# A change to a kernel

A Trainium2 kernel in Tile for eight cores. Each change is traced through the code before it is run; then its result is given, and at the end why.

## The inputs

From the reference program:

~~~python
D_MODEL = 1024
BATCH = 1
SEQ = 1024
DEPTH = 2
N_HEADS = 16
N_KV_HEADS = 4
HEAD_DIM = 64
GROUP = N_HEADS // N_KV_HEADS
ATTN_WIDTH = N_HEADS * HEAD_DIM
KV_WIDTH = N_KV_HEADS * HEAD_DIM
WINDOW = 128
BLOCK = 128
ATTN_IN = 2 * ATTN_WIDTH + 2 * KV_WIDTH
POOL_WIDTH = D_MODEL
POOL_WINDOWS = (2, 4, 8, 16)
N_POOL_GROUPS = len(POOL_WINDOWS)
POOL_GC = POOL_WIDTH // N_POOL_GROUPS
POOL_IN = 2 * POOL_WIDTH
N_MIXERS = 2
N_A = (DEPTH + 1) // 2
N_B = DEPTH // 2
EPS = 1e-6
DEPTH_2 = 1
GRID_W = 64
N_META = 16
NA_HEADS = 8
NA_HEAD_DIM = 64
NA_WIDTH = NA_HEADS * NA_HEAD_DIM
NA_WIN_H = 8
NA_WIN_W = 16
HG_HEADS = 4
HG_DK = 128
HG_DV = 128
HG_KDIM = HG_HEADS * HG_DK
HG_VDIM = HG_HEADS * HG_DV
HG_CHUNK = 16
D_FF = 4 * D_MODEL
IN_SPLIT = (NA_WIDTH, NA_WIDTH, NA_WIDTH,
            HG_KDIM, HG_KDIM, HG_KDIM, HG_VDIM, HG_VDIM,
            D_MODEL, D_MODEL)
IN_COLS = sum(IN_SPLIT)
_drawn_inputs = setup_float32
def setup_float32(seed=0):
    out = dict(first_inputs(seed))
    for name, value in second_inputs(seed + 1).items():
        if name != "x":
            out[name + "_2"] = value
    return out
def setup_float32(seed=0):
    import zlib
    import numpy as np
    out = dict(_drawn_inputs(seed))
    spreads = {}
    factors = {'attn_sinks': 8.0, 'hg_norm_2': 3.246, 'na_rpb_2': 8.0, 'hg_lb_logits_2': 3.477}
    for name, (base, spread) in spreads.items():
        noise = np.random.default_rng([zlib.crc32(name.encode()), seed]).standard_normal(out[name].shape)
        drawn = base * np.exp(spread * noise) if base else spread * noise
        out[name] = __import__('jax').numpy.asarray(drawn.astype(out[name].dtype))
    for name, factor in factors.items():
        out[name] = (out[name] * factor).astype(out[name].dtype)
    return out
def setup_inputs():
    return {k: jnp.asarray(v).astype(jnp.bfloat16) for k, v in setup_float32(0).items()}
~~~

## The kernel

This version passes the check below. Parts that the changes do not touch are left out, as marked.

~~~python
import ml_dtypes
import numpy as np
import concourse.bass as bass
import concourse.tile as tile
from concourse import mybir
from concourse.kernels.custom_comms.mesh import (
    tile_mesh_allgather_device,
    tile_mesh_alltoall_device,
)
from concourse.kernels.custom_comms.operand import get_peer_info
from concourse.libnrt import (
    TRN2_NUM_CORES_PER_NODE,
    PhysicalAddress,
    logical_to_physical_core_id,
)
BF = mybir.dt.bfloat16
F32 = mybir.dt.float32
U16 = mybir.dt.uint16
ACT = mybir.ActivationFunctionType
ALU = mybir.AluOpType
AX = mybir.AxisListType
G = [list(range(8))]
EPS = 1e-6
NEG = -1e30
NRING = 10
T2 = 17
T4 = 9
LEVELS = (1, 2, 4, 8, 16, 32, 64)
def input_shard_spec():
    return {}
# ... lines 31 to 44 left out
    halo = np.zeros((8, 128, 4, 16), np.float32)
# ... lines 46 to 80 left out
    par = np.zeros((8, 128, 2), np.float32)
# ... lines 82 to 85 left out
def kernel(tc, ins, outs):
    nc = tc.nc
    v, s, pe, gp, sy = nc.vector, nc.scalar, nc.tensor, nc.gpsimd, nc.sync
    C = {k: nc.inline_tensor(a, name="cst_" + k) for k, a in _consts().items()}
    pid = nc.partition_id()
    lo, hi = slice(0, 64), slice(64, 128)
    import contextlib
    with contextlib.ExitStack() as ctx:
        P = lambda name, bufs: ctx.enter_context(tc.sbuf_pool(name=name, bufs=bufs))
# ... lines 95 to 97 left out
        sp = P("small", 3)
        psum = ctx.enter_context(tc.psum_pool(name="psum", bufs=6))
        psumt = ctx.enter_context(tc.psum_pool(name="psumt", bufs=2))
        dpool = ctx.enter_context(tc.tile_pool(name="dram", bufs=1, space=bass.MemoryType.DRAM))
        ctx.enter_context(nc.allow_non_contiguous_dma(reason="per-core columns and small tables"))
        ctx.enter_context(tc.manual_schedule())
        def mm_bank():
            return psum.tile([128, 512], F32, name="mm", tag="mm")
        def tr_bank():
            return psumt.tile([128, 1024], BF, name="tr", tag="tr")
        def t2(name, shape=(128, 8, 128), dt=BF):
            return ap.tile(list(shape), dt, name=name, tag="t2", bufs=T2)
        def t4(name, shape=(128, 1024), dt=F32):
            return ap.tile(list(shape), dt, name=name, tag="t4", bufs=T4)
        def wtile():
            return wp.tile([128, 8, 512], BF, name="w", tag="w")
        def kpn(src, p=128):
            return src.rearrange("(k p) n -> p k n", p=p)
        def wload(src, c0, n=512):
            t = wtile()
            sy.dma_start(out=t[:, :, :n], in_=kpn(src[:, c0 : c0 + n]))
            return t
        X = ins["x"][0]
# ... lines 121 to 123 left out
        zeros = cp.tile([128, 128], BF, name="zeros")
        v.memset(zeros[:], 0.0)
        def keep_warm(n):
            b = mm_bank()
            for _ in range(n):
                pe.matmul(b[:].rearrange("p (a n) -> p a n", a=4), zeros[:], zeros[:, None, :].to_broadcast([128, 4, 128]), start=True, stop=True, skip_group_check=True)
        mhalf = cp.tile([128, 4], F32, name="mhalf")
        gp.memset(mhalf[:], -0.5)
        warm = cp.tile([128, 4], F32, name="warm")
        s.activation(warm[:], mhalf[:], ACT.Tanh)
        ident = cp.tile([128, 128], BF, name="ident")
        s.dma_start(out=ident[:], in_=C["ident"][:])
        rows = cp.tile([44, 128], BF, name="rows")
        s.dma_start(out=rows[0:16], in_=ins["norm_g"][:].rearrange("i (k p) -> (i k) p", p=128))
        zt = ap.tile([23, 64], BF, name="zt")
        gp.memset(zt[:], 0.0)
        s.dma_start(out=zt[4:19, 17:48], in_=ins["na_rpb_2"][0, bass.ds(pid, 1)].rearrange("o a b -> (o a) b"))
        swa = cp.tile([128, 512], BF, name="swa")
# ... lines 142 to 145 left out
        parity = cp.tile([128, 2], F32, name="parity")
        s.dma_start(out=parity[:], in_=C["par"][bass.ds(pid, 1)].rearrange("o p n -> (o p) n"))
        CT = dpool.tile([3, 16, 23, 32], BF, name="CT")
        def row_load(i, vec):
            n = 4 if i == 5 else 8
            sy.dma_start(out=rows[8 * i : 8 * i + n], in_=vec.rearrange("(k p) -> k p", p=128))
        W1 = ins["attn_w_in"][0]
        W2 = ins["pool_w_in"][0]
        WI = ins["w_in_2"][0]
        w_q = [wload(W1, 0)]
        w_kv = wload(W1, 1024)
        sink = cp.tile([128, 16], BF, name="sink")
        sy.dma_start(out=sink[:], in_=ins["attn_sinks"][0:1, :].partition_broadcast(128).rearrange("p o n -> p (o n)"))
        w_q.append(wload(W1, 512))
        row_load(2, ins["pool_scale"][0])
        row_load(3, ins["norm_mix_2"][0])
        w_z = [wload(W1, 1536), wload(W1, 2048)]
        row_load(4, ins["norm_mlp_2"][0])
        row_load(5, ins["hg_norm_2"][0])
        w_o1 = [wload(ins["attn_w_out"][0], 0), wload(ins["attn_w_out"][0], 512)]
        bands = cp.tile([128, 4, 128], BF, name="bands")
        sy.dma_start(out=bands[:], in_=C["bands"][bass.ds(pid, 1)].rearrange("o p g n -> (o p) g n"))
        halo = cp.tile([128, 4, 16], BF, name="halo")
        sy.dma_start(out=halo[:], in_=C["halo"][bass.ds(pid, 1)].rearrange("o p g n -> (o p) g n"))
        w_u = [wload(W2, 0), wload(W2, 512)]
        meta = t2("meta", (16, 1024))
        sy.dma_start(out=meta[:], in_=ins["meta_tokens_2"][:])
        lbl = ap.tile([128, 2], BF, name="lbl")
# ... lines 174 to 181 left out
        fg = cp.tile([128, 1024], BF, name="fg")
        sy.dma_start(out=fg[:], in_=ins["final_g"][:].partition_broadcast(128))
        w_o2 = [wload(ins["pool_w_out"][0], 0), wload(ins["pool_w_out"][0], 512)]
        nab = cp.tile([128, 6, 384], BF, name="nab")
        def bias_rows(hh):
            for rl in range(8):
                d0 = 4 + rl - 4 * hh
                gp.dma_start(
                    out=nab[rl * 16 : rl * 16 + 16, hh * 3 : hh * 3 + 3, :].rearrange("p c (a b) -> p c a b", a=12),
                    in_=CT[:, :, d0 : d0 + 12, :].rearrange("c p a b -> p c a b"),
                )
        gT = cp.tile([128, 44], F32, name="gT")
        gcol = {}
        def put_gcol(r0, r1, names):
            tb = tr_bank()
            pe.transpose(tb[:, 0:r1], rows[0:r1], ident[0:r1, 0:r1])
            v.tensor_copy(gT[:, r0:r1], tb[:, r0:r1])
            for i, name in enumerate(names):
                gcol[name] = gT[:, r0 + 8 * i : r0 + 8 * i + (4 if name == "hg" else 8)]
        def sq(parts, n=128, eng="s"):
            ss = sp.tile([128, 2], F32, name="ss", tag="ss", bufs=4)
            for i, a in enumerate(parts):
                junk = sp.tile([128, 1024], BF, name="junk", tag="junk", bufs=1)
                w = a.shape[-1]
                if eng == "s":
                    s.activation(junk[:n, 0:w], a, ACT.Square, scale=1.0 / 32, accum_out=ss[:n, i : i + 1])
                else:
                    v.scalar_tensor_tensor(junk[:n, 0:w], a, 1.0 / 1024, a, ALU.mult, ALU.mult, accum_out=ss[:n, i : i + 1])
            return ss
        def rstd(ss, n=128, parts=2):
            if parts == 1:
                v.tensor_scalar(ss[:n, 0:1], ss[:n, 0:1], EPS, None, ALU.add)
            else:
                v.tensor_scalar(ss[:n, 0:1], ss[:n, 0:1], ss[:n, 1:2], EPS, ALU.add, ALU.add)
            if parts == 3:
                v.tensor_tensor(ss[:n, 0:1], ss[:n, 0:1], ss[:n, 2:3], ALU.add)
            r = sp.tile([128, 1], F32, name="r", tag="r", bufs=4)
            gp.tensor_tensor(r[:n], ss[:n, 0:1], mhalf[:n, 0:1], ALU.pow)
            return r
        halves = [slice(0, 512), slice(512, 1024)]
        def to_T(src, r, gname, out3, n=128, split=True):
            h = scaled(src, r, n, split)
            transposed(h, gname, out3, n)
        def scaled(src, r, n=128, split=True):
            h = sp.tile([128, 1024], BF, name="h", tag="h", bufs=2)
            v.tensor_scalar(h[:n, halves[0]], src[:, halves[0]], r[:n], None, ALU.mult)
            if split:
                s.activation(h[:n, halves[1]], src[:, halves[1]], ACT.Copy, scale=r[:n])
            else:
                v.tensor_scalar(h[:n, halves[1]], src[:, halves[1]], r[:n], None, ALU.mult)
            return h
        def transposed(h, gname, out3, n=128):
            tbs = [tr_bank(), tr_bank()]
            for k in range(8):
                pe.transpose(tbs[k // 4][:, (k % 4) * n : (k % 4) * n + n], h[:n, k * 128 : (k + 1) * 128], ident[:n, :n])
            for i in range(2 if n < 128 else 1):
                v.tensor_tensor(
                    out3[:, 4 * i : 4 * i + 4], tbs[i][:, 0 : 4 * n].rearrange("p (k n) -> p k n", k=4),
                    gcol[gname][:, 4 * i : 4 * i + 4, None].to_broadcast([128, 4, n]), ALU.mult,
                )
            if n == 128:
                for k in range(4):
                    s.activation(out3[:, 4 + k], tbs[1][:, k * n : k * n + n], ACT.Copy, scale=gcol[gname][:, 4 + k : 5 + k])
        def silu2(dst, src, n=512):
            th = sp.tile([128, 512], F32, name="th", tag="th", bufs=2)
            s.activation(th[:, :n], src, ACT.Tanh, scale=0.5)
            v.scalar_tensor_tensor(dst, th[:, :n], 1.0, src, ALU.add, ALU.mult)
        hT = t4("hT", (128, 8, 256), BF)
        def square(src, dst):
            junk = sp.tile([128, 1024], BF, name="junk", tag="junk", bufs=1)
            s.activation(junk[:, 0 : src.shape[-1]], src, ACT.Square, scale=1.0 / 32, accum_out=dst)
        def sq2(x):
            ss = sp.tile([128, 2], F32, name="ss", tag="ss", bufs=4)
            square(x[:, halves[0]], ss[:, 0:1])
            junk2 = sp.tile([128, 512], F32, name="junk2", tag="th", bufs=2)
            v.scalar_tensor_tensor(junk2[:], x[:, halves[1]], 1.0 / 1024, x[:, halves[1]], ALU.mult, ALU.mult, accum_out=ss[:, 1:2])
            return ss
        ss_own = sq2(x_own)
# ... lines 260 to 262 left out
        for cv in range(3):
            zs = zt[:]
            s.dma_start(
                out=CT[cv].rearrange("c d b -> d c b"),
                in_=bass.AP(zs.tensor, zs.offset + 1 + 8 * cv, [list(zs.ap[0]), [1, 16], [1, 32]]),
            )
        keep_warm(22)
        put_gcol(0, 16, ["n0", "n1"])
        to_T(x_own[:], r_own, "n0", hT[:, :, 128:256], split=False)
        to_T(x_prev[:], r_prev, "n0", hT[:, :, 0:128], split=False)
        bias_rows(0)
        qT, szT, yT = t2("qT"), t2("szT"), t2("yT")
        flat = lambda t: t.rearrange("p j n -> p (j n)")
        def proj_T(w, hx):
            b = mm_bank()
            for j in range(4):
                for k in range(8):
                    pe.matmul(b[:, j * 128 : j * 128 + 128], w[:, k, j * 128 : j * 128 + 128], hx[:, k, :], start=k == 0, stop=k == 7)
            return b
        hO = hT[:, :, 128:256]
        def q_evac(c, b):
            s.activation(flat(qT[:, 4 * c : 4 * c + 4, :]), b[:], ACT.Copy, scale=0.125)
        nsink = cp.tile([128, 16], F32, name="nsink")
        v.tensor_scalar(nsink[:], sink[:], -1.0, None, ALU.mult)
        st = {}
        def att_m(u):
            c, two = divmod(u, 2)
            ll = slice(64 * two, 64 * two + 64)
            nm = sp.tile([128, 4], F32, name="nm", tag="nm")
            hs = nsink[:].rearrange("p (c j t) -> p c t j", c=2, t=2)[:, c, two]
            banks = []
            for jp in range(2):
                sb_ = mm_bank()
                pe.matmul(sb_[:], ident[:], swa[:], start=True, stop=False, skip_group_check=True)
                for ji in range(2):
                    j = 2 * jp + ji
                    pe.matmul(
                        sb_[:, ji * 256 : ji * 256 + 256], qT[ll, 4 * c + j, :], kTs[c][ll, j // 2, :],
                        start=False, stop=True, skip_group_check=True,
                    )
                v.tensor_reduce(nm[:, 2 * jp : 2 * jp + 2], sb_[:].rearrange("p (t n) -> p t n", t=2), AX.X, ALU.max, negate=True)
                banks.append(sb_)
            v.tensor_tensor(nm[:], nm[:], hs, ALU.min)
            es = sp.tile([128, 4], F32, name="es", tag="es")
            v.tensor_tensor(es[:], nm[:], hs, ALU.subtract)
            st[u] = banks, nm, es
        def att_e(u):
            banks, nm, es = st[u]
            pr = sp.tile([128, 4, 256], BF, name="pr", tag="pr", bufs=2)
            den = sp.tile([128, 4], F32, name="den", tag="den")
            for i in range(4):
                s.activation(pr[:, i], banks[i // 2][:, (i % 2) * 256 : (i % 2) * 256 + 256], ACT.Exp, bias=nm[:, i : i + 1], accum_out=den[:, i : i + 1])
            s.activation(es[:], es[:], ACT.Exp)
            st[u] = pr, den, es
        def att_n(u):
            pr, den, es = st[u]
            v.tensor_tensor(den[:], den[:], es[:], ALU.add)
            rd = sp.tile([128, 4], F32, name="rd", tag="rd")
            v.reciprocal(rd[:], den[:])
            for j in range(4):
                v.tensor_scalar(pr[:, j], pr[:, j], rd[:, j : j + 1], None, ALU.mult)
        def att_t(u):
            pr = st[u][0]
            tb = tr_bank()
            for j in range(4):
                for b in range(2):
                    pe.transpose(tb[:, (2 * j + b) * 128 : (2 * j + b) * 128 + 128], pr[:, j, b * 128 : b * 128 + 128], ident[:])
            pts = sp.tile([128, 1024], BF, name="pts", tag="pts", bufs=2)
            v.tensor_copy(pts[:], tb[:])
            st[u] = pts
        def att_o(u):
            c, two = divmod(u, 2)
            pts = st[u]
            if two == 0:
                st["ob"] = mm_bank()
            ob = st["ob"]
            for j in range(4):
                kv = (4 * c + j) // 2
                for b in range(2):
                    o = (2 * j + b) * 128
                    pe.matmul(
                        ob[64 * two : 64 * two + 64, j * 128 : j * 128 + 128], vt[:, b, kv * 64 : kv * 64 + 64], pts[:, o : o + 128],
                        start=b == 0, stop=b == 1, skip_group_check=True,
                    )
        def att_y(c):
            v.scalar_tensor_tensor(flat(yT[:, 4 * c : 4 * c + 4, :]), st["ob"][:], 0.5, flat(szT[:, 4 * c : 4 * c + 4, :]), ALU.mult, ALU.mult)
        qb = proj_T(w_q[0], hO)
        kTs = [ap.tile([128, 2, 256], BF, name=f"kT{i}", tag="t2", bufs=T2) for i in range(2)]
        for c in range(2):
            kb = mm_bank()
            for k in range(8):
                pe.matmul(kb[:, 0:256], w_kv[:, k, c * 128 : c * 128 + 128], hT[:, k, :], start=k == 0, stop=k == 7)
            cpy = (s.copy, v.tensor_copy)[c]
            for par, src in enumerate((lo, hi)):
                cpy(kTs[c][lo, par], kb[src, 0:256])
                cpy(kTs[c][hi, par], kb[src, 0:256])
        q_evac(0, qb)
        att_m(0)
        att_m(1)
        qb = proj_T(w_q[1], hO)
        att_e(0)
        att_n(0)
        v.tensor_scalar(flat(qT[:, 4:8, :]), qb[:], 0.125, None, ALU.mult)
        att_t(0)
        att_e(1)
        att_m(2)
        att_n(1)
        att_m(3)
        vt = t2("vt", (128, 2, 256))
        vb = mm_bank()
        for b in range(2):
            for k in range(8):
                pe.matmul(vb[:, b * 256 : b * 256 + 256], hT[:, k, b * 128 : b * 128 + 128], w_kv[:, k, 256:512], start=k == 0, stop=k == 7)
        v.tensor_copy(vt[:].rearrange("p c n -> p (c n)"), vb[:])
        att_o(0)
        att_e(2)
        att_t(1)
        zb0 = proj_T(w_z[0], hO)
        att_e(3)
        att_o(1)
        att_n(2)
        silu2(flat(szT[:, 0:4, :]), zb0[:])
        att_t(2)
        zb1 = proj_T(w_z[1], hO)
        att_y(0)
        att_n(3)
        att_o(2)
        silu2(flat(szT[:, 4:8, :]), zb1[:])
        put_gcol(16, 44, ["ps", "nx", "nm", "hg"])
        PC = [(0, slice(0, 512)), (1, slice(512, 768)), (1, slice(768, 1024))]
        def cols_mm(xT, w, ks, banks, i):
            n, cs = PC[i]
            o = slice(cs.start - 512 * n, cs.stop - 512 * n)
            for k in ks:
                pe.matmul(banks[i][:, o], xT[:, k, :], w[n][:, k, o], start=k == 0, stop=k == 7)
            return i, cs, banks[i][:, o]
        def first_half(xT, w):
            banks = [mm_bank() for _ in PC]
            for i in range(3):
                cols_mm(xT, w, range(4), banks, i)
            return banks
        def second_half(xT, w, banks):
            for i in range(3):
                yield cols_mm(xT, w, range(4, 8), banks, i)
        att_t(3)
        x1_banks = [mm_bank() for _ in PC]
        cols_mm(yT, w_o1, range(4), x1_banks, 0)
        att_o(3)
        att_y(1)
        for i in (1, 2):
            cols_mm(yT, w_o1, range(4), x1_banks, i)
        x1 = t4("x1")
        ss_x1 = sp.tile([128, 4], F32, name="ss_x1", tag="ss1")
        for i, cs, b in second_half(yT, w_o1, x1_banks):
            v.tensor_tensor(x1[:, cs], b, x_own[:, cs], ALU.add)
            square(x1[:, cs], ss_x1[:, i : i + 1])
        keep_warm(12)
        h1T = t2("h1T")
        to_T(x1[:], rstd(ss_x1, parts=3), "n1", h1T[:])
        h_meta = scaled(meta[:], rstd(sq([meta[:]], n=16), n=16, parts=1), 16, split=False)
        lb = ap.tile([128, 4], F32, name="lb")
        v.tensor_tensor(lb[:, 3:4], lbl[:, 1:2], lbl[:, 0:1], ALU.subtract)
        v.tensor_scalar(lb[:, 3:4], lb[:, 3:4], 80.0, None, ALU.min)
        s.activation(lb[:, 3:4], lb[:, 3:4], ACT.Exp)
        v.tensor_scalar(lb[:, 1:2], lb[:, 3:4], 1.0, None, ALU.add)
        v.reciprocal(lb[:, 0:1], lb[:, 1:2])
        v.tensor_scalar(lb[:, 1:2], lb[:, 0:1], lb[:, 3:4], 0.5, ALU.mult, ALU.mult)
        v.tensor_tensor(lb[:, 2:3], lb[:, 0:1], lb[:, 1:2], ALU.add)
        v.tensor_scalar(lb[:, 3:4], lb[:, 1:2], -1.0, None, ALU.mult)
        u = t2("u", (128, 1024))
        for n in range(2):
            b = mm_bank()
            for k in range(8):
                pe.matmul(b[:], h1T[:, k, :], w_u[n][:, k, :], start=k == 0, stop=k == 7)
            (s.copy, v.tensor_copy)[n](u[:, halves[n]], b[:])
        amT = ap.tile([128, 8, 16], BF, name="amT")
        uh = t2("uh", (128, 1024))
        with tc.collective(replica_groups=G, shared_outs=[uh[:]], sems=1) as cc:
            cc.remote_dma_broadcast_einops(uh[:], u[112:128, :], remote_sem=cc.sems[0], repeat="R p f -> S (R p) f")
            halo_trig = cc.last_trigger
            cc.wait_inc(cc.sems[0], 16, acquire=[uh[:]])
        def after(d, trigger):
            tc.add_manual_dep(
                d.ins, trigger.ins.name,
                mybir.DependencyInfo(mybir.DependencyClass.Sync, mybir.DependencyReason.DATA),
                reason="the gather goes first",
            )
        wtp = ap.tile([128, 8, 768], BF, name="wtp", tag="t12", bufs=1)
        for dst, src, n in (
            (128, 2048, 64), (192, 2560, 64),
            (256, 1536, 64), (320, 1024, 64),
            (0, 0, 64), (64, 512, 64),
        ):
            d = sy.dma_start(out=wtp[:, :, dst : dst + n], in_=kpn(WI[:, bass.ds(pid * 64 + src, n)]))
            after(d, halo_trig)
        sy.dma_start(out=wtp[:, :, 384:512], in_=kpn(WI[:, bass.ds((pid // 2) * 128 + 3072, 128)]))
# ... lines 459 to 464 left out
        jrev = cp.tile([128, 128], BF, name="jrev")
        sy.dma_start(out=jrev[:], in_=C["jrev"][:])
        lvl = cp.tile([128, 11, 32], U16, name="lvl")
        sy.dma_start(out=lvl[:], in_=C["lvl"][:])
        nfg = cp.tile([128, 1024], BF, name="nfg")
        sy.dma_start(out=nfg[:], in_=ins["norm_final_2"][:].partition_broadcast(128))
        bias_rows(1)
        szs = t2("szs")
        pT = t2("pT")
        for c in range(2):
            spz = t2("spz", (128, 4, 128))
            zb = proj_T(w_pz[c], h1T)
            if c == 0:
                pb, hb = [mm_bank(), mm_bank()], mm_bank()
                pb4 = [t[:].rearrange("p (c n) -> p c n", c=4) for t in pb]
                hb8 = hb[:, 0:128].rearrange("p (c n) -> p c n", c=8)
                for ct in range(8):
                    pe.matmul(pb4[ct // 4][:, ct % 4, :], u[:, ct * 128 : ct * 128 + 128], bands[:, ct // 2, :], start=True, stop=True)
                s.copy(pT[:, 0:4, 16:], pb4[0][:, :, 16:])
                v.tensor_copy(pT[:, 4:8, 16:], pb4[1][:, :, 16:])
                hh16 = sp.tile([128, 8, 16], F32, name="hh16", tag="hh16", bufs=1)
                v.tensor_copy(hh16[:, 0:4], pb4[0][:, :, 0:16])
                v.tensor_copy(hh16[:, 4:8], pb4[1][:, :, 0:16])
                transposed(h_meta, "nx", amT[:], 16)
            silu2(flat(spz[:]), zb[:])
            gp_ps = gcol["ps"][:, 4 * c : 4 * c + 4, None].to_broadcast([128, 4, 128])
            v.tensor_tensor(szs[:, 4 * c : 4 * c + 4], spz[:], gp_ps, ALU.mult)
        for ct in range(8):
            pe.matmul(hb8[:, ct], uh[:, ct * 128 : ct * 128 + 128], halo[:, ct // 2, :], start=True, stop=True)
        v.tensor_tensor(pT[:, :, 0:16], hb8, hh16[:], ALU.add)
        y2T = t2("y2T")
        for c in range(2):
            b = mm_bank()
            for j in range(4):
                g, m = (4 * c + j) // 2, (4 * c + j) % 2
                for k in range(2):
                    pe.matmul(b[:, j * 128 : j * 128 + 128], w_mix[:, 2 * g + k, m * 128 : m * 128 + 128], pT[:, 2 * g + k, :], start=k == 0, stop=k == 1)
            v.scalar_tensor_tensor(flat(y2T[:, 4 * c : 4 * c + 4, :]), b[:], 0.5, flat(szs[:, 4 * c : 4 * c + 4, :]), ALU.mult, ALU.mult)
        x2_banks = [mm_bank() for _ in PC]
        x2, y2 = t4("x2"), t4("y2")
        ss1 = sp.tile([128, 4], F32, name="ss1", tag="ss1")
        ss2 = sp.tile([128, 4], F32, name="ss2", tag="ss2")
        for i in range(3):
            _, cs, b = cols_mm(y2T, w_o2, range(8), x2_banks, i)
            v.tensor_tensor(x2[:, cs], b, x1[:, cs], ALU.add)
            v.tensor_tensor(y2[:, cs], x2[:, cs], fg[:, cs], ALU.mult)
            square(x2[:, cs], ss1[:, i : i + 1])
            square(y2[:, cs], ss2[:, i : i + 1])
        keep_warm(13)
        v.tensor_scalar(ss1[:, 0:1], ss1[:, 0:1], ss1[:, 1:2], EPS, ALU.add, ALU.add)
        v.tensor_tensor(ss2[:, 0:1], ss2[:, 0:1], ss2[:, 1:2], ALU.add)
        v.tensor_tensor(ss1[:, 0:1], ss1[:, 0:1], ss1[:, 2:3], ALU.add)
        v.tensor_scalar(ss2[:, 0:1], ss1[:, 0:1], EPS, ss2[:, 0:1], ALU.mult, ALU.add)
        v.tensor_tensor(ss2[:, 0:1], ss2[:, 0:1], ss2[:, 2:3], ALU.add)
        ra = sp.tile([128, 1], F32, name="ra", tag="ra")
        gp.tensor_tensor(ra[:], ss2[:, 0:1], mhalf[:, 0:1], ALU.pow)
        rx = sp.tile([128, 1], F32, name="rx", tag="rx")
        gp.tensor_tensor(rx[:], ss1[:, 0:1], mhalf[:, 0:1], ALU.pow)
        aT = t2("aT")
        to_T(y2[:], ra, "nx", aT[:])
        aTp = [t4(f"aT{i}", (128, 8, 2, 128), BF) for i in range(4)]
        with tc.collective(replica_groups=G, shared_outs=[a[:] for a in aTp], sems=4) as cc:
# ... lines 527 to 531 left out
        x3 = t4("x3")
        v.tensor_scalar(x3[:], y2[:], rx[:], None, ALU.mult)
        sgT = t2("sgT", (128, 4, 128))
        silu2(flat(sgT[:]), proj_T(w_g, aT)[:])
        sgh = t2("sgh", (128, 4, 128))
        v.scalar_tensor_tensor(sgh[:], sgT[:], 0.5, gcol["hg"][:, :, None].to_broadcast([128, 4, 128]), ALU.mult, ALU.mult)
        NT = 1040
        u_ = t4("u_", (128, NT))
        nak = t2("nak", (64, NT))
        ivm = ap.tile([16, 128], BF, name="ivm")
        nvm2 = ap.tile([128, 128], BF, name="nvm2")
        gp.memset(nvm2[:], 0.0)
        prs = [ap.tile([128, 512], BF, name=f"prn{i}") for i in range(4)]
        for i in range(4):
            gp.memset(prs[i][:, 400:512], 0.0)
        b = mm_bank()
        for t in range(2):
            for k in range(8):
                pe.matmul(b[:, t * 16 : t * 16 + 16], wtp[:, k, t * 128 : t * 128 + 128], amT[:, k, :], start=k == 0, stop=k == 7)
        v.tensor_copy(nak[:, 0:16], b[hi, 0:16])
        s.activation(u_[:, 0:16], b[:, 16:32], ACT.Tanh, scale=0.5)
        b = mm_bank()
        for k in range(8):
            pe.matmul(b[0:16, 0:192], amT[:, k, :], wtp[:, k, 320:512], start=k == 0, stop=k == 7)
        for t in range(2):
            v.tensor_scalar(nvm2[0:16, 64 * t : 64 * t + 64], b[0:16, 0:64], parity[0:16, t : t + 1], None, ALU.mult)
        v.tensor_copy(ivm[:], b[0:16, 64:192])
        v.tensor_tensor(nab[:], nab[:], namv, ALU.add)
        first = []
        def wload2(out, src):
            h = out.shape[1] // 2
            d = sy.dma_start(out=out[:, 0:h], in_=src[:, 0:h])
            sy.dma_start(out=out[:, h:], in_=src[:, h:])
            if not first:
                after(d, trig)
                first.append(d)
        def full(src, c0):
            t = wtile()
            wload2(t[:], kpn(src[:, c0 : c0 + 512]))
            return t
        rows4 = lambda t: t[:].rearrange("p a b -> p (a b)").rearrange("p (k n) -> p k n", k=4)
# ... lines 573 to 585 left out
        def tp(m0, half):
            b = mm_bank()
            for k in range(8):
                pe.matmul(b[:], wtp[:, k, m0 : m0 + 128], aTp[k // 2][:, 4 * half : 4 * half + 4, k % 2, :], start=k == 0, stop=k == 7)
            return b
# ... lines 591 to 594 left out
        lb_, c_, lbc, nc_ = (lb[:, i : i + 1] for i in range(4))
        gp.memset(Sx[hi, 0:16], 0.0)
        gp.memset(Px[lo, 0:16], 0.0)
        bq = [mm_bank(), mm_bank()]
        for kp in range(4):
            for half in range(2):
# ... lines 601 to 603 left out
        for half in range(2):
            th = sp.tile([128, 512], F32, name="th", tag="th", bufs=2)
            s.activation(th[lo], bq[half][lo, :], ACT.Tanh, scale=0.5)
            ths.append(th)
        tots = {1: F}
        def tot_of(h):
            n0 = 0 if h <= 8 else 16
            tot = tots[h]
            tv = tot[:, n0 // h :].rearrange("p (b two) -> p b two", two=2) if h > 1 else tot[:].rearrange("p (b two) -> p b two", two=2)
            return tv
        def next_tot(h):
            tv = tot_of(h)
            nb = tv.shape[1]
            nt = ap.tile([128, nb], F32, name=f"tot{h}")
            v.tensor_tensor(nt[:, :, None], tv[:, :, 0:1], tv[:, :, 1:2], ALU.mult)
            tots[2 * h] = nt
        def nv_windows(half):
            b3 = bq[half][hi, :].rearrange("p (a r c) -> p a r c", r=4, c=64)
            for g in range(4):
                s.copy(nvw[half][hi, :, g], b3[:, :, :, W0[g] : W0[g] + 32])
        for half in range(2):
            cs = halves[half]
# ... lines 626 to 645 left out
        def kk_copy():
            gp.tensor_scalar(kk[:], u_[:, 16:], lb[:, 3:4], lb[:, 1:2], ALU.mult, ALU.add)
        def qk(half):
            lev["qk", half] = tp(0, half)
        def qk_out(half):
            cs = halves[half]
            b = lev["qk", half]
            s.activation(
                naq[:, cs].rearrange("p (g r c) -> p r g c", g=4, r=8),
                b[lo, :].rearrange("p (r g c) -> p r g c", g=4, r=8), ACT.Copy, scale=0.125,
            )
            s.copy(nak[:, 16 + 512 * half : 528 + 512 * half], b[hi, :])
        def ivs(half, js=range(4)):
            if 0 in js:
                lev["iv", half] = mm_bank()
            b = lev["iv", half]
            for j in js:
                for k in range(8):
                    pe.matmul(b[:, j * 128 : j * 128 + 128], aTp[k // 2][:, 4 * half + j, k % 2, :], wtp[:, k, 384:512], start=k == 0, stop=k == 7)
        def iv_out(half):
            s.copy(flat(iv[:, 4 * half : 4 * half + 4, :]), lev["iv", half][:])
        At, KsT, Qin = t2("At"), t2("KsT"), t2("Qin")
        Ac = ap.tile([128, 8, 32], BF, name="Ac", tag="t1", bufs=1)
        kmT = ap.tile([64, 16], BF, name="kmT")
        lev = {}
        def level(h, fwd=None, bwd=None):
# ... lines 672 to 674 left out
            T = t2(f"T{h}", (128, NT))
# ... lines 676 to 702 left out
        def q_in_pool():
            fl = lambda t: t[:, 16:].rearrange("p (b two h) -> p b two h", two=2, h=64)
            e1 = tot_of(64)[:, :, 1:2].to_broadcast([128, 8, 64])
            Qo = Qin[:].rearrange("p c (two h) -> p c two h", two=2)
            gp.tensor_tensor(Qo[hi, :, 0], fl(Sx)[hi, :, 0], e1[hi], ALU.mult)
        def q_in():
            fl = lambda t: t[:, 16:].rearrange("p (b two h) -> p b two h", two=2, h=64)
            Qo = Qin[:].rearrange("p c (two h) -> p c two h", two=2)
            s.copy(Qo[hi, :, 1], fl(Sx)[hi, :, 1])
            s.copy(Qo[lo, :, 0], fl(Px)[lo, :, 0])
# ... lines 713 to 742 left out
        def diag_mm():
            b = mm_bank()
            for c in range(8):
                for blk in range(4):
                    r0 = 32 * blk
                    pe.matmul(b[r0 : r0 + 32, c * 32 : c * 32 + 32], k3[:, c, r0 : r0 + 32], q3[:, c, r0 : r0 + 32], start=True, stop=True)
            lev["d"] = b
        def diag_out():
            v.copy_predicated(Ac[:], lvl[:, 10:11, :].to_broadcast([128, 8, 32]), lev["d"][:, 0:256].rearrange("p (c n) -> p c n", c=8))
        def merge():
            for blk in range(4):
                r = slice(32 * blk, 32 * blk + 32)
                (v.tensor_copy, s.copy)[blk % 2](At[r, :, 32 * blk : 32 * blk + 32], Ac[r])
# ... lines 756 to 761 left out
        def na_v():
            lev["vw"] = tr_bank()
            for rb in range(4):
                for g in range(4):
                    o = (rb * 4 + g) * 64
                    pe.transpose(lev["vw"][:, o : o + 64], nvw[rb // 2][hi, rb % 2, g].rearrange("p r c -> p (r c)"), ident[hi, 64:128])
        def vw_out():
            s.copy(vwt[:], lev["vw"][:])
        def vw_place():
            v4 = vwt[:].rearrange("p (a b c) -> p a b c", a=4, b=4)
            for i in range(2):
                for t in range(2):
                    gp.tensor_scalar(vw[i][:, :, :, 64 * t : 64 * t + 64], v4[:, 2 * i : 2 * i + 2], parity[:, t : t + 1], None, ALU.mult)
        def na_s(i):
            hh, g = divmod(i, 4)
            cv = (0, 1, 1, 2)[g]
            b = mm_bank()
            lq = naq[:, i * 128 : i * 128 + 128]
            pe.matmul(b[:, 0:384], jrev[:], nab[:, hh * 3 + 2 - cv, :], start=True, stop=False, skip_group_check=True)
            pe.matmul(b[:, 0:384], lq, k3n[:, 4 * hh : 4 * hh + 12, W0[g] : W0[g] + 32], start=False, stop=True, skip_group_check=True)
            pe.matmul(b[:, 384:400], lq, nak[:, 0:16], start=True, stop=True, skip_group_check=True)
            na[i] = b
        def na_m(i):
            nm = sp.tile([128, 1], F32, name="nm1", tag="nm1")
            v.tensor_reduce(nm[:], na[i][:, 0:400], AX.X, ALU.max, negate=True)
            na[i] = na[i], nm
        def na_e(i):
            b, nm = na[i]
            pr = prs[i % 4]
            den = sp.tile([128, 1], F32, name="den1", tag="den1")
            s.activation(pr[:, 0:400], b[:, 0:400], ACT.Exp, bias=nm[:], accum_out=den[:])
            na[i] = pr, den
        def na_n(i, eng=None):
            pr, den = na[i]
            rd = sp.tile([128, 1], F32, name="rd1", tag="rd1")
            v.reciprocal(rd[:], den[:])
            (eng or v).tensor_scalar(pr[:, 0:400], pr[:, 0:400], rd[:], None, ALU.mult)
        def na_t(i):
            pr = na[i][0]
            tb = tr_bank()
            for j in range(4):
                pe.transpose(tb[:, j * 128 : j * 128 + 128], pr[:, j * 128 : j * 128 + 128], ident[:])
            na[i] = tb
        def na_c(i, cpy=None):
            tb = na[i]
            pt = sp.tile([128, 512], BF, name="ptn", tag="ptn", bufs=2)
            (cpy or s.copy)(pt[:], tb[:, 0:512])
            na[i] = pt, tb
        def na_o(i):
            hh, g = divmod(i, 4)
            pt, tb = na[i]
            ob = tb[:, 512:768].bitcast(F32)
            for j in range(3):
                pe.matmul(ob, vw[(hh + j) // 2][:, (hh + j) % 2, g, :], pt[:, j * 128 : j * 128 + 128], start=j == 0, stop=False, skip_group_check=True)
            pe.matmul(ob, nvm2[:], pt[:, 384:512], start=False, stop=True, skip_group_check=True)
            na[i] = ob
        def na_w(i, cpy=None):
            hh, g = divmod(i, 4)
            ob = na[i]
            (cpy or v.tensor_copy)(
                ona4[:, 8 * hh : 8 * hh + 8, 16 * g : 16 * g + 16], ob.rearrange("p (r c) -> p r c", r=8)
            )
        tgl = [t2(f"tgl{i}") for i in range(2)]
        def gate(gi, half):
            for p in range(2):
                gate_part(gi, half, p)
        def gate_part(gi, half, p):
            if p == 0:
                lev["g", gi, half] = mm_bank()
            b, m0 = lev["g", gi, half], 512 + 128 * gi
            for k in range(4 * p, 4 * p + 4):
                pe.matmul(b[:], wtp[:, k, m0 : m0 + 128], aTp[k // 2][:, 4 * half : 4 * half + 4, k % 2, :], start=k == 0, stop=k == 7)
        def gate_out(gi, half):
            b = lev["g", gi, half]
            s.activation(tgl[gi][:, 4 * half : 4 * half + 4, :], b[:].rearrange("p (r t) -> p r t", r=4), ACT.Tanh, scale=0.5)
        Kst, Sb, oh = t2("Kst"), t2("Sb"), t2("oh")
        Dc = ap.tile([128, 8], F32, name="Dc")
        km = ap.tile([16, 64], BF, name="km")
        St = t4("St", (128, 8, 128))
        def state_dc():
            tot = tots[128] = ap.tile([128, 8], F32, name="tot128")
            t64 = tot_of(64)
            gp.tensor_tensor(tot[:, :, None], t64[:, :, 0:1], t64[:, :, 1:2], ALU.mult)
            gp.tensor_copy(Dc[lo], tot[lo])
            for j in range(8):
                gp.tensor_copy(Dc[hi, j : j + 1], tot[hi, 7 - j : 8 - j])
            gp.memset(St[hi, 0, :], 0.0)
            gp.memset(Sb[hi, 7, :], 0.0)
        def km_t():
            lev["km"] = tr_bank()
            pe.transpose(lev["km"][0:16, 0:64], kmT[:], ident[lo, 0:64])
        def km_out():
            s.copy(km[:], lev["km"][0:16, 0:64])
        def s0_mm():
            lev["s0"] = lev["km"][:, 512:768].bitcast(F32)
            pe.matmul(lev["s0"][lo], km[:], ivm[:], start=True, stop=True)
        def s0_out():
            s.copy(St[lo, 0, :], lev["s0"][lo])
        def state_t():
            tbs = [tr_bank(), tr_bank()]
            for i, c in enumerate((0, 7, 1, 6, 2, 5, 3, 4)):
                pe.transpose(tbs[i // 4][:, (i % 4) * 128 : (i % 4) * 128 + 128], KsT[:, c, :], ident[:])
            v.tensor_copy(flat(Kst[:, 0:4]), tbs[0][:, 0:512])
            s.copy(flat(Kst[:, 4:8]), tbs[1][:, 0:512])
        def state_u():
            U = [mm_bank(), mm_bank()]
            slot = {0: 0, 7: 1, 1: 2, 6: 3, 2: 4, 5: 5, 3: 6, 4: 7}
            for j in range(7):
                for half, c in ((lo, j), (hi, 7 - j)):
                    pe.matmul(U[j // 4][half, (j % 4) * 128 : (j % 4) * 128 + 128], Kst[:, slot[c], half], iv[:, c, :], start=True, stop=True)
            lev["U"] = U
        def scan(j):
            v.scalar_tensor_tensor(St[:, j + 1, :], St[:, j, :], Dc[:, j : j + 1], lev["U"][j // 4][:, (j % 4) * 128 : (j % 4) * 128 + 128], ALU.mult, ALU.add)
            s.copy(Sb[hi, 6 - j], St[hi, j + 1])
            if j in (2, 4, 6):
                a = {2: 0, 4: 4, 6: 6}[j]
                v.tensor_copy(Sb[lo, a : j + 2], St[lo, a : j + 2])
        def state_out():
            bA, bB = mm_bank(), mm_bank()
            for i, c in enumerate((3, 4, 2, 5, 1, 6, 0, 7)):
                b = (bA, bB)[i // 4]
                o = slice((c - 2) * 128, (c - 1) * 128) if i < 4 else slice((c % 4) * 128 if c < 2 else (c - 4) * 128, ((c % 4) + 1) * 128 if c < 2 else (c - 3) * 128)
                pe.matmul(b[:, o], At[:, c, :], iv[:, c, :], start=True, stop=False)
                pe.matmul(b[:, o], Qin[:, c, :], Sb[:, c, :], start=False, stop=True)
            s.activation(flat(oh[:, 2:6, :]), bA[:], ACT.Copy, scale=0.5)
            v.tensor_scalar(flat(oh[:, 0:2, :]), bB[:, 0:256], 0.5, None, ALU.mult)
            v.tensor_scalar(flat(oh[:, 6:8, :]), bB[:, 256:512], 0.5, None, ALU.mult)
# ... lines 889 to 896 left out
        ssq = sp.tile([128, 4], F32, name="ssq", tag="ssq")
        rq = sp.tile([128, 4], F32, name="rq", tag="rq")
# ... lines 899 to 901 left out
        def hg_sum():
            gp.tensor_tensor(o4[:], ohr4[:, :, 0], ohr4[:, :, 1], ALU.add)
        def hg_sq():
            for i in range(4):
                junk = sp.tile([128, 1024], BF, name="junk", tag="junk", bufs=1)
                if i < 2:
                    s.activation(junk[:, 0:128], o4[:, i], ACT.Square, scale=128**-0.5, accum_out=ssq[:, i : i + 1])
                else:
                    v.scalar_tensor_tensor(og[:, i * 128 : i * 128 + 128], o4[:, i], 1.0 / 128, o4[:, i], ALU.mult, ALU.mult, accum_out=ssq[:, i : i + 1])
        def hg_rstd():
            v.tensor_scalar(ssq[:], ssq[:], EPS, None, ALU.add)
            gp.tensor_tensor(rq[:], ssq[:], mhalf[:], ALU.pow)
            for i in range(4):
                gp.tensor_scalar(og[:, i * 128 : i * 128 + 128], o4[:, i], rq[:, i : i + 1], None, ALU.mult)
        def hg_t():
            tb = lev["og"] = tr_bank()
            for i in range(4):
                pe.transpose(tb[:, i * 128 : i * 128 + 128], og[:, i * 128 : i * 128 + 128], ident[:])
        def hg_norm():
            tb = lev["og"]
            v.tensor_tensor(flat(ogT[:]), tb[:, 0:512], flat(sgh[:]), ALU.mult)
        def hg_proj(n):
            bh = mm_bank()
            for j in range(4):
                o = slice(j * 128, j * 128 + 128)
                for k in range(4):
                    pe.matmul(bh[:, o], w_hgv[:, k, 512 * n + j * 128 : 512 * n + j * 128 + 128], ogT[:, k, :], start=k == 0, stop=k == 3)
            v.scalar_tensor_tensor(tbs[:, 4 * n : 4 * n + 4], tg[1][:, 4 * n : 4 * n + 4, :], 1.0, bh[:].rearrange("p (j t) -> p j t", j=4), ALU.add, ALU.mult)
# ... lines 930 to 1036 left out
        for n in range(2):
# ... lines 1038 to 1042 left out
            tas = sp.tile([128, 4, 128], F32, name="tas", tag="th", bufs=2)
# ... lines 1044 to 1047 left out
        ss4 = sp.tile([128, 4], F32, name="ss4", tag="ss1")
        for i, cs, b in second_half(mixT, w_ow, x4_banks):
# ... lines 1050 to 1057 left out
        hid = ap.tile([128, 32, 128], BF, name="hid", tag="t12", bufs=1)
        for n in range(8):
            b = proj_T(w_up[n], mT)
            rl = sp.tile([128, 512], F32, name="rl", tag="th", bufs=2)
# ... lines 1062 to 1064 left out
        ss5 = sp.tile([128, 4], F32, name="ss5", tag="ss1")
        x5_banks = [mm_bank() for _ in PC]
        def down(i, ks):
            n, cs = PC[i]
            o = slice(cs.start - 512 * n, cs.stop - 512 * n)
            for k in ks:
                pe.matmul(x5_banks[i][:, o], hid[:, k, :], rows4(w_dn[k // 4])[:, k % 4, cs], start=k == 0, stop=k == 31)
            return cs, x5_banks[i][:, o]
# ... lines 1073 to 1106 left out
~~~

## The check

Each version is built for the chip and then run in the instruction-level simulator with its race detector on. The run must end, and the outputs must be finite and agree with the reference within bounds. A version can fail by a data race, a semaphore race, a deadlock, NaN or inf, wrong values, a read of memory that it has not written, or a refusal by the build. The simulator fills memory that was never written with NaN and refuses most reads of bytes that still belong to an earlier tile. Tile gives a tile its slot at its first write; tiles of one tag take their slots in the order in which the code first writes them, while other ready work may be reordered; a deadlock over slots is found when the kernel is built.

## Change 1, to the kernel above

~~~diff
--- before.py
+++ after.py
@@ -266,10 +266,12 @@
                 out=CT[cv].rearrange("c d b -> d c b"),
                 in_=bass.AP(zs.tensor, zs.offset + 1 + 8 * cv, [list(zs.ap[0]), [1, 16], [1, 32]]),
             )
-        keep_warm(22)
+        keep_warm(24)
         put_gcol(0, 16, ["n0", "n1"])
         to_T(x_own[:], r_own, "n0", hT[:, :, 128:256], split=False)
+        keep_warm(3)
         to_T(x_prev[:], r_prev, "n0", hT[:, :, 0:128], split=False)
+        keep_warm(3)
         bias_rows(0)
         qT, szT, yT = t2("qT"), t2("szT"), t2("yT")
         flat = lambda t: t.rearrange("p j n -> p (j n)")
@@ -327,8 +329,10 @@
             for j in range(4):
                 for b in range(2):
                     pe.transpose(tb[:, (2 * j + b) * 128 : (2 * j + b) * 128 + 128], pr[:, j, b * 128 : b * 128 + 128], ident[:])
+            st[u] = tb
+        def att_c(u, cpy):
             pts = sp.tile([128, 1024], BF, name="pts", tag="pts", bufs=2)
-            v.tensor_copy(pts[:], tb[:])
+            cpy(pts[:], st[u][:])
             st[u] = pts
         def att_o(u):
             c, two = divmod(u, 2)
@@ -347,47 +351,54 @@
         def att_y(c):
             v.scalar_tensor_tensor(flat(yT[:, 4 * c : 4 * c + 4, :]), st["ob"][:], 0.5, flat(szT[:, 4 * c : 4 * c + 4, :]), ALU.mult, ALU.mult)
         qb = proj_T(w_q[0], hO)
+        q_evac(0, qb)
         kTs = [ap.tile([128, 2, 256], BF, name=f"kT{i}", tag="t2", bufs=T2) for i in range(2)]
         for c in range(2):
             kb = mm_bank()
             for k in range(8):
                 pe.matmul(kb[:, 0:256], w_kv[:, k, c * 128 : c * 128 + 128], hT[:, k, :], start=k == 0, stop=k == 7)
-            cpy = (s.copy, v.tensor_copy)[c]
-            for par, src in enumerate((lo, hi)):
-                cpy(kTs[c][lo, par], kb[src, 0:256])
-                cpy(kTs[c][hi, par], kb[src, 0:256])
-        q_evac(0, qb)
+            for dst in (lo, hi):
+                for par, src in enumerate((lo, hi)):
+                    s.copy(kTs[c][dst, par], kb[src, 0:256])
+        vt = t2("vt", (128, 2, 256))
+        def vb_mm(b):
+            if b == 0:
+                st["vb"] = mm_bank()
+            for k in range(8):
+                pe.matmul(st["vb"][:, b * 256 : b * 256 + 256], hT[:, k, b * 128 : b * 128 + 128], w_kv[:, k, 256:512], start=k == 0, stop=k == 7)
         att_m(0)
         att_m(1)
         qb = proj_T(w_q[1], hO)
         att_e(0)
+        v.tensor_scalar(flat(qT[:, 4:8, :]), qb[:], 0.125, None, ALU.mult)
+        vb_mm(0)
         att_n(0)
-        v.tensor_scalar(flat(qT[:, 4:8, :]), qb[:], 0.125, None, ALU.mult)
+        att_m(2)
+        att_e(1)
         att_t(0)
-        att_e(1)
-        att_m(2)
+        vb_mm(1)
         att_n(1)
         att_m(3)
-        vt = t2("vt", (128, 2, 256))
-        vb = mm_bank()
-        for b in range(2):
-            for k in range(8):
-                pe.matmul(vb[:, b * 256 : b * 256 + 256], hT[:, k, b * 128 : b * 128 + 128], w_kv[:, k, 256:512], start=k == 0, stop=k == 7)
-        v.tensor_copy(vt[:].rearrange("p c n -> p (c n)"), vb[:])
+        att_e(2)
+        att_c(0, s.copy)
+        s.copy(vt[:].rearrange("p c n -> p (c n)"), st["vb"][:])
+        att_t(1)
+        att_e(3)
+        att_c(1, v.tensor_copy)
         att_o(0)
-        att_e(2)
-        att_t(1)
+        att_n(2)
+        att_o(1)
         zb0 = proj_T(w_z[0], hO)
-        att_e(3)
-        att_o(1)
-        att_n(2)
+        att_t(2)
+        att_c(2, v.tensor_copy)
+        zb1 = proj_T(w_z[1], hO)
+        att_n(3)
         silu2(flat(szT[:, 0:4, :]), zb0[:])
-        att_t(2)
-        zb1 = proj_T(w_z[1], hO)
+        att_o(2)
+        att_t(3)
+        att_c(3, s.copy)
+        silu2(flat(szT[:, 4:8, :]), zb1[:])
         att_y(0)
-        att_n(3)
-        att_o(2)
-        silu2(flat(szT[:, 4:8, :]), zb1[:])
         put_gcol(16, 44, ["ps", "nx", "nm", "hg"])
         PC = [(0, slice(0, 512)), (1, slice(512, 768)), (1, slice(768, 1024))]
         def cols_mm(xT, w, ks, banks, i):
@@ -404,7 +415,6 @@
         def second_half(xT, w, banks):
             for i in range(3):
                 yield cols_mm(xT, w, range(4, 8), banks, i)
-        att_t(3)
         x1_banks = [mm_bank() for _ in PC]
         cols_mm(yT, w_o1, range(4), x1_banks, 0)
         att_o(3)
@@ -474,6 +484,11 @@
         for c in range(2):
             spz = t2("spz", (128, 4, 128))
             zb = proj_T(w_pz[c], h1T)
+            if c == 1:
+                for ct in range(8):
+                    pe.matmul(hb8[:, ct], uh[:, ct * 128 : ct * 128 + 128], halo[:, ct // 2, :], start=True, stop=True)
+                v.tensor_tensor(pT[:, :, 0:16], hb8, hh16[:], ALU.add)
+            silu2(flat(spz[:]), zb[:])
             if c == 0:
                 pb, hb = [mm_bank(), mm_bank()], mm_bank()
                 pb4 = [t[:].rearrange("p (c n) -> p c n", c=4) for t in pb]
@@ -485,13 +500,8 @@
                 hh16 = sp.tile([128, 8, 16], F32, name="hh16", tag="hh16", bufs=1)
                 v.tensor_copy(hh16[:, 0:4], pb4[0][:, :, 0:16])
                 v.tensor_copy(hh16[:, 4:8], pb4[1][:, :, 0:16])
-                transposed(h_meta, "nx", amT[:], 16)
-            silu2(flat(spz[:]), zb[:])
             gp_ps = gcol["ps"][:, 4 * c : 4 * c + 4, None].to_broadcast([128, 4, 128])
             v.tensor_tensor(szs[:, 4 * c : 4 * c + 4], spz[:], gp_ps, ALU.mult)
-        for ct in range(8):
-            pe.matmul(hb8[:, ct], uh[:, ct * 128 : ct * 128 + 128], halo[:, ct // 2, :], start=True, stop=True)
-        v.tensor_tensor(pT[:, :, 0:16], hb8, hh16[:], ALU.add)
         y2T = t2("y2T")
         for c in range(2):
             b = mm_bank()
@@ -501,15 +511,22 @@
                     pe.matmul(b[:, j * 128 : j * 128 + 128], w_mix[:, 2 * g + k, m * 128 : m * 128 + 128], pT[:, 2 * g + k, :], start=k == 0, stop=k == 1)
             v.scalar_tensor_tensor(flat(y2T[:, 4 * c : 4 * c + 4, :]), b[:], 0.5, flat(szs[:, 4 * c : 4 * c + 4, :]), ALU.mult, ALU.mult)
         x2_banks = [mm_bank() for _ in PC]
+        for i in range(3):
+            cols_mm(y2T, w_o2, range(4), x2_banks, i)
+        transposed(h_meta, "nx", amT[:], 16)
         x2, y2 = t4("x2"), t4("y2")
         ss1 = sp.tile([128, 4], F32, name="ss1", tag="ss1")
         ss2 = sp.tile([128, 4], F32, name="ss2", tag="ss2")
         for i in range(3):
-            _, cs, b = cols_mm(y2T, w_o2, range(8), x2_banks, i)
+            _, cs, b = cols_mm(y2T, w_o2, range(4, 8), x2_banks, i)
             v.tensor_tensor(x2[:, cs], b, x1[:, cs], ALU.add)
             v.tensor_tensor(y2[:, cs], x2[:, cs], fg[:, cs], ALU.mult)
             square(x2[:, cs], ss1[:, i : i + 1])
-            square(y2[:, cs], ss2[:, i : i + 1])
+            if i < 2:
+                square(y2[:, cs], ss2[:, i : i + 1])
+            else:
+                junk2 = sp.tile([128, 512], F32, name="junk2", tag="th", bufs=2)
+                v.scalar_tensor_tensor(junk2[:, 0:256], y2[:, cs], 1.0 / 1024, y2[:, cs], ALU.mult, ALU.mult, accum_out=ss2[:, i : i + 1])
         keep_warm(13)
         v.tensor_scalar(ss1[:, 0:1], ss1[:, 0:1], ss1[:, 1:2], EPS, ALU.add, ALU.add)
         v.tensor_tensor(ss2[:, 0:1], ss2[:, 0:1], ss2[:, 1:2], ALU.add)
~~~

### Trace

1. Hunks, in order.
 - Warm-up: `keep_warm(24)` plus two `keep_warm(3)`, each taking one "mm" bank and TensorE time.
 - `att_t`: it stores `st[u] = tb`; a new `att_c(u, cpy)` allocates "pts" and copies the "tr" bank out.
 - Attention sequence: `q_evac(0, qb)` moves up, the kT copies all go to `s.copy`, the v projection becomes `vb_mm(b)` through `st["vb"]`, and the calls att_m/e/n/t/c/o/y are reordered.
 - The old `att_t(3)` before `x1_banks` is removed.
 - Pool part: the halo matmuls and the `pT[:, :, 0:16]` add move into the `c == 1` trip, `silu2` moves earlier, and `transposed(h_meta, ...)` moves down.
 - x2 part: `cols_mm` is split into k 0-3 and 4-7, and one square goes to VectorE with a "th" tile.

2. Does the extra warm-up upset "mm" slots? Each `keep_warm` allocates one bank, written only by TensorE matmuls with `start=True`, and nothing reads it. A later user of the slot is on the same in-order TensorE queue. `zeros` is set by `v.memset(zeros[:], 0.0)` at the top. Nothing there.

3. Do the "tr" banks (2 slots) and `st[u]` follow the split? The call order is t(0), c(0), t(1), c(1), t(2), c(2), t(3), c(3), then `put_gcol`. Each c(u) comes before t(u+2), so the slot's reader precedes its next writer. `att_t(u)` reads `st[u][0]`, which is `pr`, because `att_e` set `(pr, den, es)`. `att_n(u)` precedes t(u) for every u: n(0), n(1), n(2) and n(3) all stand earlier. `att_c` then reads `tb`, and `att_o` reads `pts`. The names hold.

4. "pr" has 2 slots. e(2) takes the slot of e(0), last read by t(0), which is issued before e(2). e(3) takes the slot of e(1), last read by t(1), which stands directly before e(3). "pts" has 2 slots: c(2) needs o(0) and c(3) needs o(1), and both are written earlier. "nm", "es" and "den" have 3 slots: the fourth `es`, from m(3), needs n(0), and the fourth `den`, from e(3), needs n(0) too; both are earlier. No slot cycle appears here.

5. "mm" banks, numbered from `qb` and taken in rotation of 6: qb0 is 1, the kb banks are 2 and 3, m(0) has 4 and 5, m(1) has 6 and 7, qb1 is 8, vb is 9, m(2) has 10 and 11, m(3) has 12 and 13, the first ob is 14, zb0 is 15, zb1 is 16, the second ob is 17.
 - Bank 7 follows 1, released by `q_evac(0, qb)`. Banks 8 and 9 follow the kb banks, released by `s.copy`.
 - Banks 10 and 11 follow 4 and 5, released by e(0). Banks 12 and 13 follow 6 and 7, released by e(1), which precedes m(3).
 - Bank 14 follows 8, released by the `qT[:, 4:8, :]` tensor_scalar. Bank 15 follows 9, released by the `vt` copy.
 - Banks 16 and 17 follow 10 and 11, released by e(2).
 Every release stands before the reuse in code order.

6. Is `vt` written before `att_o(0)`? `vb_mm(0)` and `vb_mm(1)` fill columns 0-255 and 256-511, and `s.copy(vt[:]..., st["vb"][:])` precedes `att_o(0)`. `vb_mm(1)` starts with `start=True` at k = 0 in the same bank after group 0 has ended; the Trainium skill's PSUM page says `first_mm` clears bits, not data, so columns 0-255 keep their result. That is fine.

7. Who reads `st["ob"]`, and under which allocation? `att_o(u)` has `if two == 0: st["ob"] = mm_bank()`. So o(0) creates bank 14 (heads of c = 0, partitions 0-63), and o(1) fills partitions 64-127 of it. o(2) has `divmod(2, 2) = (1, 0)`, so it rebinds `st["ob"]` to bank 17. `att_y(c)` reads `st["ob"][:]` whatever c is.

8. The order in the new text is `att_o(2)`, `att_t(3)`, `att_c(3, s.copy)`, `silu2(flat(szT[:, 4:8, :]), zb1[:])`, then `att_y(0)`. In the old text `att_y(0)` came right after zb1's projection and before `att_o(2)`. Now `att_y(0)` runs when `st["ob"]` is bank 17.

9. What does bank 17 hold then? o(2) wrote `ob[0:64, ...]`, columns 0-511 for j = 0..3. Partitions 64-127 are written only by o(3), which stands later, after `cols_mm(yT, w_o1, range(4), x1_banks, 0)`. `att_y(0)` takes `st["ob"][:]`, all 128 partitions. So partitions 64-127 of the new tile are read without any write to them as this tile. Their bytes come from an earlier tenant of the slot: by the rotation of step 5, a score bank of `att_m(2)`, written over all partitions by `sb_`. Can o(3) be ordered before this read? The dependence follows the code: the read is recorded first, so o(3) becomes a later write that waits for it. Moreover, the first `cols_mm` needs the `yT` columns 0-3 that this read produces and sits before o(3) on TensorE. The read therefore always meets the unwritten half.

10. The lower half is wrong as well: it is the c = 1 output multiplied into `yT[:, 0:4]`, and bank 14 is never read. That would give wrong values, but the refused read of the upper half comes in the same instruction.

11. The remaining places. In the `c == 1` trip `hb8`, `hh16` and `uh` were defined at c == 0 or earlier, and `pT[:, :, 0:16]` is written before the `w_mix` matmuls. `v.tensor_tensor(pT[:, :, 0:16], hb8, hh16[:], ALU.add)` has one PSUM input, which the skill's PSUM page allows. `h_meta` keeps its "h" slot until `transposed`, and the next "h" tile, for `to_T(y2[:], ...)`, takes the slot of x1's h. `amT` is read only after the collective. `junk2` has 512 fp32 columns and 256 are written, with `accum_out` in column 2 of `ss2`. The split `cols_mm` keeps start at k = 0 and stop at k = 7; its three groups use separate banks. None of these fails.

12. Weighing: the one fault is certain on every schedule, at `att_y(0)` after `att_o(2)`. The forecast is that the run stops at a read of partitions 64-127 of the second `ob` bank, bytes that this tile has not written and that belong to an earlier tile. Wrong values would follow only if that read were let through.

Verdict before the run: it reads memory that it has not written, or goes out of bounds (chance of passing: 2 in 100).

### Result

The version read memory that it had not written, or went out of bounds.

~~~text
concourse.bass_interp.WorkerFailure: Worker process crashed during simulation: 1 (exit code 1), 2 (exit code 1), 3 (exit code 1), 4 (exit code 1), 5 (exit code 1), 6 (exit code 1), 7 (exit code 1), 8 (exit code 1)
Worker 1 raised RuntimeError: Attempt to read data for psum tensor mm_643 (id: 28) accessed memory that's potentially conflicting with
- mm_429 (line 105, id: 17)
(The other workers' errors are in this exception's `raised`, and on stderr.)
~~~

## Trying a fix

Steps 7 to 9 found this fault: mm_643 (id 28) is the second `ob`, read by `att_y(0)`, and mm_429 (id 17) an earlier `mm_bank()` tile from line 105. The repair tried here places `att_y(0)` after its `szT` half and before `att_o(2)` rebinds `st["ob"]`.

~~~diff
--- before.py
+++ after.py
@@ -395,9 +395,9 @@
         att_n(3)
         silu2(flat(szT[:, 0:4, :]), zb0[:])
+        att_y(0)
         att_o(2)
         att_t(3)
         att_c(3, s.copy)
         silu2(flat(szT[:, 4:8, :]), zb1[:])
-        att_y(0)
         put_gcol(16, 44, ["ps", "nx", "nm", "hg"])
         PC = [(0, slice(0, 512)), (1, slice(512, 768)), (1, slice(768, 1024))]
~~~

`att_y(0)` now reads the first `ob`, whose two partition halves `att_o(0)` and `att_o(1)` filled, and `att_y(1)` reads the second after `att_o(3)`. The first bank is released before `x1_banks` is taken, and no tile is added. The remaining risk is a second fault hidden in the reordered pool part or the later `transposed(h_meta, ...)`; their printed uses and slot orders hold, so passing is likely. Chance of passing: 90 in 100.

The patched version passed the check.

The pass confirms that `att_y(0)` before `att_o(2)` clears the refused read and that no second fault hid behind it under this check; the patched version was not run on a chip. It is a cure: the call reads the bank that `att_o(0)` and `att_o(1)` filled. It gives up the change's place for `att_y(0)` after the second `silu2`. No run tested the moved pool hunks alone.

## Why change 1 failed

A shared name gives whatever it was bound to last when the call is made. `att_o(u)` binds `st["ob"]` anew whenever `two == 0`, so the reader for one c has to stand between that c's second `att_o` and the next c's first. The kernel before change 1 kept this by order alone: `att_y(0)`, then `att_o(2)`.

A chip would be harmed (not run): the code multiplies the wrong heads' output and stale bytes into `yT[:, 0:4]`.

The trace in hindsight. Steps 7 to 9 decided it: "`att_y(c)` reads `st["ob"][:]` whatever c is", with the call order and the half-written tile.

Step 9 is likely false in "a score bank of `att_m(2)`": PSUM tiles counted in printed order make the second `ob` the 28th and the v-projection bank the 17th, which fits the ids. That also goes against step 5's "taken in rotation of 6", which would put bank 11 under bank 17; the true predecessor is likely bank 9 in that step's numbering. The finding does not depend on it, since any earlier tenant gives the refusal.

Step 10's second fault, the c = 1 output in `yT[:, 0:4]`, is absent from the patched version. Its pass also settles that the slot reuse and the moved pool lines hold under this check.

To carry over. When calls are reordered around a helper that rebinds a shared dictionary entry, check for each reader which binding is current at its new place and whether every partition it reads has been written by then.
